# A change to a kernel

A Trainium2 kernel in raw Bass. Each change is traced through the code before it is run; then its result is given, and at the end why.

## The inputs

From the reference program:

~~~python
D_MODEL = 1024
BATCH = 1
SEQ = 512
DEPTH = 1
N_HEADS = 8
HEAD_DIM = 64
V_DIM = 2 * HEAD_DIM
QK_WIDTH = N_HEADS * 2 * HEAD_DIM
ATTN_WIDTH = N_HEADS * V_DIM
Q_BLOCK = 128
SSM_WIDTH = D_MODEL // 2
SSM_GROUP = 16
SSM_GROUPS = SSM_WIDTH // SSM_GROUP
SSM_STATE = 64
DT_MIN = 1e-3
DT_MAX = 1e-1
D_FF = 4 * D_MODEL
N_BUCKETS = 32
MAX_DISTANCE = 128
EPS = 1e-6
IN_WIDTH = 2 * QK_WIDTH + ATTN_WIDTH + SSM_WIDTH + 2 * D_MODEL
SPLITS = [QK_WIDTH, 2 * QK_WIDTH, 2 * QK_WIDTH + ATTN_WIDTH,
          2 * QK_WIDTH + ATTN_WIDTH + SSM_WIDTH,
          2 * QK_WIDTH + ATTN_WIDTH + SSM_WIDTH + D_MODEL]
kernel_name = 'hybrid_diffattn_s5_gated_block'
~~~

The reference program's inputs, by name, type and shape:

~~~text
x: float32 [1, 512, 1024]
g_mix: float32 [1, 1024]
w_in: float32 [1, 1024, 5632]
lambda_q1: float32 [1, 64]
lambda_k1: float32 [1, 64]
lambda_q2: float32 [1, 64]
lambda_k2: float32 [1, 64]
subln_g: float32 [1, 128]
rel_bias: float32 [32, 8]
ssm_a_re: float32 [1, 32, 64]
ssm_a_im: float32 [1, 32, 64]
ssm_log_dt: float32 [1, 32]
ssm_b_re: float32 [1, 32, 64, 16]
ssm_b_im: float32 [1, 32, 64, 16]
ssm_c_re: float32 [1, 32, 16, 64]
ssm_c_im: float32 [1, 32, 16, 64]
ssm_d: float32 [1, 512]
w_glu: float32 [1, 512, 2048]
w_out: float32 [1, 1024, 1024]
g_mlp: float32 [1, 1024]
w1: float32 [1, 1024, 4096]
w2: float32 [1, 4096, 1024]
g_final: float32 [1024]
~~~

## The kernel

This version passes the check below. Parts that the changes do not touch are left out, as marked.

~~~python
import math
from contextlib import ExitStack
import numpy as np
import concourse.bass as bass
from concourse import mybir
from concourse.alu_op_type import AluOpType as ALU
ACT = mybir.ActivationFunctionType
F32 = mybir.dt.float32
F32R = mybir.dt.float32r
P = 128
SEQ, D_MODEL = 512, 1024
N_HEADS, HEAD_DIM, V_DIM = 8, 64, 128
# ... lines 13 to 49 left out
def build(nc, x, g_mix, w_in, lambda_q1, lambda_k1, lambda_q2, lambda_k2, subln_g, rel_bias,
# ... lines 51 to 77 left out
    S = sb("S", [P, 2, PAIRS, CHUNKS])
# ... lines 79 to 160 left out
    ps = ctx.enter_context(nc.psum_tensor("ps", [P, 8, 512], F32))
# ... lines 162 to 197 left out
    qk_copied = sem("qk_copied"); qk_lo_done = sem("qk_lo_done")
    score_ready = sem("score_ready"); first_map = sem("first_map"); score_read = sem("score_read"); nmax_ready = sem("nmax_ready")
    exp_done = sem("exp_done"); att_step = sem("att_step"); wT_ready = sem("wT_ready")
    wT_copied = sem("wT_copied"); pv_done = sem("pv_done"); o_squared = sem("o_squared")
    o_gated = sem("o_gated"); rsub_step = sem("rsub_step"); mixed_done = sem("mixed_done")
    f_relu = sem("f_relu"); f_hi_done = sem("f_hi_done")
    f_sq = sem("f_sq"); f_lo_done = sem("f_lo_done"); out_ready = sem("out_ready"); gained = sem("gained")
    row2_ready = sem("row2_ready"); out_ready_hi = sem("out_ready_hi"); row2_gained = sem("row2_gained")
    row3_middle = sem("row3_middle"); row3_sides = sem("row3_sides")
    block = ctx.enter_context(nc.Block())
    def col_unit(w, c0):
        return w[:, c0:c0 + P].rearrange("(k p) n -> p k n", p=P)
    def row_unit(w, r0, c0):
        return w[r0:r0 + 2 * P, c0:c0 + 512].rearrange("(k p) n -> p k n", p=P)
    def unit_source(u):
        if u < U_V:
            return row_unit(w_in, 256 * u, COL_U)
        if u < U_GA:
            return row_unit(w_in, 256 * ((u - U_V) % 4), COL_V + 512 * ((u - U_V) // 4))
        if u < U_QK:
            return row_unit(w_in, 256 * ((u - U_GA) % 4), COL_GA + 512 * ((u - U_GA) // 4))
        if u < U_GS:
            return col_unit(w_in, ((u - U_QK) % 2) * COL_K + P * ((u - U_QK) // 2))
        if u < U_GLU:
            return row_unit(w_in, 256 * ((u - U_GS) % 4), COL_GS + 512 * ((u - U_GS) // 4))
        if u < U_OUT:
            c = (u - U_GLU) // 2
            return row_unit(w_glu, 256 * ((u - U_GLU) % 2), (1 - c % 2) * D_MODEL + 512 * (c // 2))
        if u < U_MLP:
            return row_unit(w_out, 256 * ((u - U_OUT) % 4), 512 * ((u - U_OUT) // 4))
    NATS = 3 * 12
    def up_source(c, n):
        c0 = 1024 * c + P * n
        return w1[:, c0:c0 + P].rearrange("(k p) n -> p k n", p=P)
    def down_source(c, m):
        x, y = ((0, 0), (0, 1), (1, 1), (1, 0))[m // 2]
        r0 = 1024 * c + 512 * (m % 2)
        rows = w2[r0:r0 + 512, 512 * y:512 * y + 512].rearrange("(k x p) n -> x p k n", x=2, p=P)
        return rows[x]
    def raw_slot(m):
        return raw[:, m, :] if m < RING else raw2[:, m - RING, :]
    def raw_pair(m):
        return raw[:, 2 * m:2 * m + 2, :] if m < 2 else raw2[:, 2 * m - 4:2 * m - 2, :]
    B11, B12, B22, B21 = (raw_pair(m) for m in range(4))
    def raw_landed(eng, c, m, down):
        if m < RING:
            eng.wait_ge(raw_in[m], 16 * (U_MLP // RING + 2 * c + down + 1))
        else:
            eng.wait_ge(raw2_in[m - RING], 16 * (2 * c + down + 1))
    def up_unit(c, n):
        return U_MLP + STEPS * c + n
    def turn_of(c, j):
        return 7 - j if c == LAST_FF and j in (3, 4) else j
    def product_unit(c, j, i):
        return U_MLP + STEPS * c + UPS + 2 * turn_of(c, j) + i
    def product_raw(j, i):
        return (raw_slot(i), raw_slot(6 + i), raw_slot(i), T1_w[:, i, :], raw_slot(2 + i), raw_slot(4 + i),
                raw_slot(6 + i))[j]
    def up_bank(c, n):
        return (6, 7, 0, 1, 6, 7, 6, 7)[n] if c == 0 else 6 + n % 2
    def product_bank(c, j, t):
        if c == LAST_FF and j >= 5:
            return 2 * (j - 5) + t
        return (0, 6, 2, 6, 4, 6, 6)[j] + t
    def product_done(eng, c, j, t):
        if t == 0:
            eng.wait_ge(nat_ready, NATS + PRODUCTS * c + turn_of(c, j) + 1)
        else:
            eng.wait_ge(unit_used, product_unit(c, j, 1) + 1)
    def last_unit(c):
        if c < 2:
            return U_V + 4 * c + 3
        if c < 4:
            return U_GA + 4 * (c - 2) + 3
        if c < 6:
            return U_GS + 4 * (c - 4) + 3
        if c < 10:
            return U_GLU + 2 * (c - 6) + 1
        return U_OUT + 4 * (c - 10) + 3
    def qk_bank(v):
        if v == 1:
# ... lines 279 to 288 stand in the diff
        return ps[:, bank, c0:c0 + P * (i + 1)]
    def paired(n):
        return n < TOK * (N_HEADS - 1)
    def turned_bank(n):
        return B_QK if paired(n) and n % TOK == TOK - 1 else B_WT
    def scores_needed(n):
        return TOK * (n // TOK) + (1, 4, 4, 4)[n % TOK]
    def gate_bank(c, t):
        return (B_QK, B_GATE)[t % 2] if c == 4 else t
    def ut_bank(n):
        return (6, 7, 4, 5)[n]
    def turn_y_bank(k):
        return (5, 6, 7, 4)[k]
    def turn_bank(g, k):
        if g == 2 and k >= 4:
            return k - 4
        return B_T + k % 4
    B_COLS, B_FREE = 7, 6
    def x_turned(p, k):
        return ps[:, k % 4, 256 * (k // 4):256 * (k // 4) + 256]
    def pair_cols(p):
        return slice(256 * p, 256 * p + 256)
    def h_count(g, k):
        return KT * (g + 1) + k + 1 if g else k + 1
    def wait_rows(eng, c, t):
        if t < TOK - 1:
            eng.wait_ge(nat_ready, (TOK - 1) * c + t + 1)
        else:
            eng.wait_ge(unit_used, last_unit(c) + 1)
    @block.sync
    def _(sp):
        def load_x(t):
            sp.dma_start(mixA[:, t, :], x[0, P * t:P * t + P, :]).then_inc(x_in[t], 16)
        def load_raw(u):
            if u >= RING:
                sp.wait_ge(w_lo_done, u - RING + 1)
            dst = raw[:, u % RING, :]
            src = unit_source(u)
            sp.dma_start(dst.rearrange("p (k n) -> p k n", k=src.shape[1]), src).then_inc(raw_in[u % RING], 16)
        def load_bias(h):
            if h >= 2:
                sp.wait_ge(score_read, 2 * TOK * (h - 1))
            else:
                sp.wait_ge(taps_mm, 1)
                sp.wait_ge(frow_done, 16)
            for p0 in range(0, P, SKEW):
                src = bass.AP(frow_dram.tensor, h * SKEW * BIAS_W + P - 1 - p0, [[BIAS_W - 1, SKEW], [1, SEQ]])
                sp.dma_start(bias[p0:p0 + SKEW, h % 2, :], src).then_inc(bias_in[h % 2], 16)
        for p in range(2):
            load_x(2 * p)
            load_x(2 * p + 1)
            load_raw(2 * p)
            load_raw(2 * p + 1)
        for src, dst in ((ssm_log_dt[0].rearrange("(i two) -> i two", two=2), dtt[:, 0, :]),
                         (ssm_a_re[0].rearrange("(i two) s -> i (two s)", two=2), prm[:, 0, :]),
                         (ssm_a_im[0].rearrange("(i two) s -> i (two s)", two=2), prm[:, 1, :])):
            sp.dma_start(dst, src).then_inc(prm_in, 16)
        for src, dst in ((bass.AP(subln_g.tensor, 0, [[0, P], [1, V_DIM]]), gsub[:, :]),
                         (bass.AP(lambda_q1.tensor, 0, [[0, P], [1, HEAD_DIM]]), lamv[:, 0, 0, :]),
                         (bass.AP(lambda_k1.tensor, 0, [[0, P], [1, HEAD_DIM]]), lamv[:, 0, 1, :]),
                         (bass.AP(lambda_q2.tensor, 0, [[0, P], [1, HEAD_DIM]]), lamv[:, 1, 0, :]),
                         (bass.AP(lambda_k2.tensor, 0, [[0, P], [1, HEAD_DIM]]), lamv[:, 1, 1, :]),
                         (rel_bias, rb[:, :]), (onehot, oneh[:, :]),
                         (ssm_b_re[0].rearrange("(i two) s h -> (two s) i h", two=2), b_nat[:, 0, :, :]),
                         (ssm_b_im[0].rearrange("(i two) s h -> (two s) i h", two=2), b_nat[:, 1, :, :]),
                         (ssm_c_re[0].rearrange("(t g) h s -> (g h) t s", g=8), c_nat[:, 0, :, 0, :]),
                         (ssm_c_re[0].rearrange("(t g) h s -> (g h) t s", g=8), c_nat[:, 0, :, 1, :]),
                         (ssm_c_im[0].rearrange("(t g) h s -> (g h) t s", g=8), c_nat[:, 1, :, 0, :]),
                         (ssm_c_im[0].rearrange("(t g) h s -> (g h) t s", g=8), c_nat[:, 1, :, 1, :])):
            sp.dma_start(dst, src).then_inc(consts_in, 16)
        def load_u():
            sp.wait_ge(u_stored, 16)
            for g2 in range(2):
                src = bass.AP(u_dram.tensor, 256 * g2, [[CHUNK * SSM_WIDTH, CHUNKS], [SSM_WIDTH, CHUNK], [1, 256]])
                dst = u_nat[64 * g2:64 * g2 + 64, :, :, :].rearrange("p t i h -> p t (i h)")
                sp.dma_start(dst, src).then_inc(u_loaded, 16)
        def store_taps():
            sp.wait_ge(taps_set, 2 * UT)
            sp.dma_start(taps_dram.rearrange("(b p) n -> p b n", p=P), taps[:, :, :]).then_inc(taps_stored, 16)
        def load_toep():
# ... lines 369 to 516 left out
    def _(act):
# ... lines 518 to 880 left out
        for c0, done in ((512, row3_middle), (768, row3_sides)):
            part = x2[:, TOK - 1, c0:c0 + 256]
            nc.scalar.activation(part, part, ACT.Identity, scale=rstd[:, 2, TOK - 1:TOK]).then_inc(done, 1)
    @block.vector
    def _(dve):
# ... lines 886 to 1491 left out
        for c0, done in ((256, row3_middle), (0, row3_sides)):
            part = x2[:, TOK - 1, c0:c0 + 256]
            STT(out=part, in0=part, scalar=rstd[:, 2, TOK - 1:TOK], in1=gfin[:, c0:c0 + 256],
                op0=ALU.mult, op1=ALU.mult).then_inc(done, 1)
    @block.tensor
    def _(pe):
# ... lines 1498 to 1667 left out
            pe.wait_ge(taps_set, 1)
            for ri in range(2):
                for i in range(PAIRS):
                    for g2 in range(2):
                        half = slice(64 * g2, 64 * g2 + 64)
                        mm = nc.tensor.matmul(ps[half, B_S + 2 * ri + i // 8, 64 * (i % 8):64 * (i % 8) + 64],
                                              BT[:, i, ri, half], UTc[:, i, half], start=True, stop=True,
                                              tile_position=(0, 64 * g2))
                mm.then_inc(drive_mm, 1)
        def readouts(b):
            if b == 0:
                pe.wait_ge(S_turned, 64)
                pe.wait_ge(CL_kept, 2)
                pe.wait_ge(CL_crossed, 32)
                pe.wait_ge(toep_in, 16 * CHUNK)
            pe.wait_ge(score_read, 2 * TOK * (b + 1))
            for i in range(4 * b, 4 * b + 4):
                for g2 in range(2):
                    half = slice(64 * g2, 64 * g2 + 64)
                    nc.tensor.matmul(ps[half, B_Y, P * (i % 4):P * (i % 4) + P], UTc[:, i, half],
                                     toep[:, 2 * i + g2, :], start=True, stop=False, tile_position=(0, 64 * g2))
                for g2 in range(2):
                    half = slice(64 * g2, 64 * g2 + 64)
                    mm = nc.tensor.matmul(ps[half, B_Y, P * (i % 4):P * (i % 4) + P], Sx[:, g2, i, :],
                                          CLx[:, g2, i, :], start=False, stop=True, tile_position=(0, 64 * g2))
            mm.then_inc(y_mm, 1)
        def turn_y():
            pe.wait_ge(y_ordered, TOK)
            pe.wait_ge(y_copied, UT)
            for k in range(UT):
                if turn_y_bank(k) in (B_QK, B_GATE):
                    pe.wait_ge(nat_copied, 5 * TOK)
                else:
                    pe.wait_ge(score_read, 2 * BLOCKS)
                for t in range(TOK):
                    rows = y_rows[:, t, 4 * k:4 * k + 4, :, :].rearrange("p i g h -> p (i g h)")
                    mm = nc.tensor.transpose(ps[:, turn_y_bank(k), P * t:P * t + P], rows, ident[:, :])
                mm.then_inc(y_turned, 1)
        for u in range(U_V, U_QK):
            row_unit_mm(u, (u - U_V) // 4, (u - U_V) % 4, 4, hT_hi, hT_lo, None, 0)
            if u == U_V:
                turn_prm()
                bias_row()
            if u == U_V + 1:
                turn_c()
            if u == U_V + 3:
                turn_u()
            if u == U_BT:
                turn_bl(0)
            if u == U_BT + 1:
                turn_bl(1)
            if u == U_TAPS:
                kernel_taps()
            if u == U_DRIVE:
                drive()
        def qk_part(v, ks):
            u = U_QK + v
            if ks[0] == 0:
                pe.wait_ge(w_lo_done, u + 1)
                if v == 1:
                    pe.wait_ge(nat_copied, 3 * TOK + 1)
                elif v % 2:
                    pe.wait_ge(qk_lo_done, v - 1)
                    pe.wait_ge(score_read, 2 * TOK * (v // 2 - 1) + 4)
                elif v:
                    pe.wait_ge(qk_lo_done, v - 1)
                    if v >= 4:
                        pe.wait_ge(wT_copied, TOK * (v // 2 - 1))
                else:
                    pe.wait_ge(drive_read, 4)
            mm = col_mm(u, qk_bank(v), ks)
            if ks[-1] == KT - 1:
                unit_done(mm)
        for v in range(2):
            qk_part(v, range(KT))
        def scores(h):
            if h == 0:
                pe.wait_ge(nat_copied, 4 * TOK)
                pe.wait_ge(qk_lo_done, 2)
            else:
# ... lines 1748 to 1756 stand in the diff
                if (i, m, part) == (TOK - 1, 1, HI_HI) and 1 <= h <= UT:
                    pe.wait_ge(y_copied, h)
                rows = slice(HEAD_DIM * m, HEAD_DIM * m + HEAD_DIM)
                q = qk_lo(0, h) if part == LO_HI else q_hi[:, h % 2, :]
                k = qk_lo(1, h) if part == HI_LO else k_hi[:, h % 2, :]
                mm = nc.tensor.matmul(score_place(TOK * h + i, m), q[rows, P * i:P * i + P], k[rows, 0:P * (i + 1)],
                                      start=(part == HI_HI), stop=(part == HI_LO))
                if (i, m, part) == (1, 0, HI_LO):
                    mm.then_inc(first_map, 1)
                if (i, m, part) == (0, 0, HI_LO):
                    mm.then_inc(score_ready, 1)
            mm.then_inc(score_ready, 3)
        def turn_w(n):
            pe.wait_ge(att_step, 3 * n + 3)
            i = n % TOK
            if paired(n) and i == TOK - 1:
                pe.wait_ge(qk_lo_done, 2 * (n // TOK) + 3)
            elif n and not (paired(n) and i == 1):
                pe.wait_ge(wT_copied, n)
            c0 = P if paired(n) and i == 1 else 0
            for j in range(i + 1):
                mm = nc.tensor.transpose(ps[:, turned_bank(n), c0 + P * j:c0 + P * j + P], Pm[:, n % 2, 0, P * j:P * j + P],
                                         ident[:, :])
            mm.then_inc(wT_ready, 1)
        def pv(n):
            h, i = n // TOK, n % TOK
            pe.wait_ge(wT_copied, n + 1)
            if i == 0 and h:
                pe.wait_ge(o_gated, TOK * h)
            for j in range(i + 1):
                mm = nc.tensor.matmul(ps[:, B_O, P * i:P * i + P], wT[:, n % 2, P * j:P * j + P],
                                      V[:, j, V_DIM * h:V_DIM * h + V_DIM], start=(j == 0), stop=(j == i))
            mm.then_inc(pv_done, 1)
        def gate_tile(t):
            nat_free(4, t)
            for r in range(4):
                u = U_GS + r
                pe.wait_ge(w_lo_done, u + 1)
                for k2 in range(2):
                    k = 2 * r + k2
                    tc_, wc = slice(P * t, P * t + P), slice(512 * k2, 512 * k2 + 512)
                    mm = mm3(ps[:, gate_bank(4, t), :], hT_hi[:, k, tc_], hT_lo[:, k, tc_], w_hi[:, u % RING, wc],
                             w_lo[:, u % RING, wc], k == 0, k == KT - 1)
                if t == TOK - 1:
                    unit_done(mm)
            if t < TOK - 1:
                mm.then_inc(nat_ready, 1)
        for h in range(N_HEADS - 1):
            a = TOK * h
            if h == 0:
                qk_part(2, range(0, 3))
            scores(h)
            if h:
                pv(a - 2)
                pv(a - 1)
            qk_part(2 * h + 2, range(0 if h else 3, KT))
            turn_w(a)
            turn_w(a + 1)
            qk_part(2 * h + 3, range(KT))
            pv(a)
            pv(a + 1)
            turn_w(a + 2)
            turn_w(a + 3)
            if h < UT:
                readouts(h)
        for n in range(TOK * (N_HEADS - 1), BLOCKS):
            if n % TOK == 0:
                scores(N_HEADS - 1)
                pv(n - 2)
                pv(n - 1)
            gate_tile(n % TOK)
            if n % TOK:
                pv(n - 1)
            turn_w(n)
        row_unit_mm(U_GS + 4, 5, 0, 4, hT_hi, hT_lo, None, 0, range(0, 1))
        pv(BLOCKS - 1)
        row_unit_mm(U_GS + 4, 5, 0, 4, hT_hi, hT_lo, None, 0, range(1, 2))
        turn_y()
        for u in range(U_GS + 4, U_GLU):
            row_unit_mm(u, 5, u - U_GS - 4, 4, hT_hi, hT_lo, None, 0, range(2, TOK) if u == U_GS + 4 else range(TOK))
# ... lines 1837 to 1952 left out
~~~

## The check

Each version is built for the chip and then run in the instruction-level simulator with its race detector on. The run must end, and the outputs must be finite and agree with the reference within bounds. A version can fail by a data race, a semaphore race, a deadlock, NaN or inf, wrong values, a read of memory that it has not written, or a refusal by the build. The simulator fills memory that was never written with NaN and refuses most reads of bytes that still belong to an earlier tile.

## Change 1, to the kernel above

~~~diff
--- before.py
+++ after.py
@@ -279,10 +279,10 @@
             return B_SCORE
         return (B_QK, B_GATE)[v % 2]
     HI_HI, LO_HI, HI_LO = range(3)
-    SCORE_ORDER = ((2, 0, 0), (2, 1, 0), (2, 0, 1), (2, 1, 1), (2, 0, 2), (2, 1, 2),
-                   (1, 0, 0), (0, 1, 0), (0, 1, 1), (1, 0, 1), (0, 1, 2), (1, 0, 2),
-                   (3, 1, 0), (0, 0, 0), (0, 0, 1), (3, 1, 1), (0, 0, 2), (3, 0, 0), (3, 1, 2),
-                   (3, 0, 1), (1, 1, 0), (1, 1, 1), (3, 0, 2), (1, 1, 2))
+    SCORE_ORDER = ((1, 0, 0), (0, 1, 0), (1, 0, 1), (0, 1, 1), (1, 0, 2), (0, 1, 2),
+                   (2, 0, 0), (2, 1, 0), (2, 0, 1), (2, 1, 1), (2, 0, 2), (2, 1, 2),
+                   (1, 1, 0), (0, 0, 0), (1, 1, 1), (0, 0, 1), (1, 1, 2), (0, 0, 2),
+                   (3, 0, 0), (3, 1, 0), (3, 0, 1), (3, 1, 1), (3, 0, 2), (3, 1, 2))
     def score_place(n, m):
         i = n % TOK
         bank, c0 = ((B_SCORE + m, 0), (5, 256 * m), (B_SCORE + m, P), (6 + m, 0))[i]
@@ -1748,9 +1748,9 @@
                 pe.wait_ge(qk_copied, 2 * h + 2)
                 pe.wait_ge(score_read, 2 * TOK * h)
             for i, m, part in SCORE_ORDER:
-                if (i, m, part) == (2, 0, LO_HI):
+                if (i, m, part) == (1, 0, LO_HI):
                     pe.wait_ge(qk_lo_done, 2 * h + 1)
-                if (i, m, part) == (2, 0, HI_LO):
+                if (i, m, part) == (1, 0, HI_LO):
                     pe.wait_ge(qk_lo_done, 2 * h + 2)
                 if (i, m, part) == (1, 1, HI_HI):
                     pe.wait_ge(first_map, h + 1)
~~~

### Trace

1. The diff, hunk by hunk.
- Hunk 1 reorders the 24 entries of `SCORE_ORDER`. It touches score banks `B_SCORE`, `B_SCORE+1`, 5, 6 and 7, and moves the issue points of the `first_map` and `score_ready` increments and the `y_copied` wait.
- Hunk 2 moves the two in-loop `qk_lo_done` waits from block 2, map 0 to block 1, map 0.

2. Coverage: the new list has four blocks, two maps and three parts, 24 distinct triples. Each (i, m) meets parts 0, 1, 2 in that order, so `start=(part == HI_HI)` and `stop=(part == HI_LO)` still open and close every group.

3. Do two open groups share a bank? `score_place` gives block 0 `(B_SCORE + m, 0)`, block 1 `(5, 256 * m)`, block 2 `(B_SCORE + m, P)` and block 3 `(6 + m, 0)`. The first six entries alternate bank 5 and `B_SCORE+1`; the next six alternate `B_SCORE` and `B_SCORE+1`, after (0,1) has closed. Then bank 5 alternates with `B_SCORE`, after (1,0) and (2,0) have closed; then 6 with 7. No `start` clears the written bits of an unfinished sum, which is the zero-region hazard the Trainium skill's PSUM page describes.

4. Do row tiles collide? `rows` is 0–63 for m=0 and 64–127 for m=1. Only bank 5 receives both maps. (1,0,HI_LO) increments `first_map` at entry 5, and (1,1,HI_HI) at entry 13 waits `first_map >= h + 1`. That wait closes the question within one head.

5. Are low operands read too early? The first LO_HI is (1,0,1), with the wait for `2 * h + 1`; the first HI_LO is (1,0,2), with the wait for `2 * h + 2`. Both precede all other users of those parts, so the operands are covered.

6. Can a score reader meet a PE write? `scores_needed` gives 1 for block 0. The first `score_ready` increment is on (0,0,HI_LO), entry 18, after (0,1) has finished. Only banks 6 and 7 are written afterwards, so the block 0 reads in `B_SCORE+m` are undisturbed. The last increment of 3 sits on (3,1,2); PE matmuls complete in order, so it covers the rest. The `y_copied` wait still precedes the first (3,1) write.

7. What does the first matmul now overwrite? Formerly (2,0,0) wrote `B_SCORE`, and bank 5 was first written at entry 7, after (2,0,HI_LO) had waited `qk_lo_done >= 2 * h + 2`. Now (1,0,0) writes bank 5 first. For h=0 the preamble waits `qk_lo_done >= 2`. For h=1 it waits only `qk_copied >= 4` and `score_read >= 8`; the waits `qk_lo_done >= 3` and `>= 4` come at entries 3 and 5.

8. Is bank 5 a projection bank? The constants' lines are left out. The waits identify it: `qk_part` for odd v from 3 on uses `B_GATE` and waits `score_read >= 2 * TOK * (v // 2 - 1) + 4`. At v=3 this is 4, two reads each for blocks 0 and 1 of head 0. Such a wait fits a bank shared with block 1, whose bank is 5; even v has no such wait. `turn_y_bank(k) in (B_QK, B_GATE)` over banks 5, 6, 7, 4 is consistent with this.

9. Does producing the low part still read that bank? The producer's body is left out, but `qk_part` waits `qk_lo_done >= v - 1` before rewriting the bank of v-2: at v=5, count 4 means v=3 is finished. `turn_w` likewise waits `qk_lo_done >= 2 * (n // TOK) + 3` before taking `B_QK`. These guards treat `qk_lo_done`, rather than `qk_copied`, as the release of the projection bank.

10. Trip h=1: v=3 left its product in bank 5. `qk_copied >= 4` reports its high copy, while its low part can still be reading bank 5. The new (1,0,0) then writes columns 0–255 there. `score_read >= 8` reports head 0 score reads, and no printed line ties it to the v=3 low part. Trip h=4 has the same gap with v=9, and h=7 with v=15. The Trainium skill's PSUM page says two engines on one bank and quadrant collide, and that the hardware does not stall.

11. The remaining waits create no new cycle: `y_copied` comes after the first `score_ready`, and `qk_lo_done` depends on projections already issued. Wrong values could follow from overwriting the low producer's input, but the unordered accesses are met first.

12. Forecast: a data race on bank 5 from head 1, between the first block 1 score matmul and the low-part read of the odd projection. The residual doubt is the unseen bank constants and producer order.

Verdict before the run: it fails with a data race (chance of passing: 8 in 100).

### Result

The version failed with a data race.

~~~text
PsumBankConflict: PSUM bank conflict (core 0): PE WRITE(ps) and the earlier DVE READ(ps) both use PSUM bank 5, partitions 0-31, and nothing orders them: the earlier instruction is DVE instruction #275 and engine PE is only synchronized with DVE instructions through #274.
Prior Instruction I-2345 : DVE TensorTensor wait:S[qk_copied]>=4 out=[dt.float32r@k_lo_111_set+512:[[1024, 128], [1, 512]]] in=[dt.float32@ps_set+2560:[[4096, 128], [1, 512]], dt.float32@k_hi_64_set+512:[[1024, 128], [1, 512]]] op=AluOpType.subtract  update:S[qk_lo_done]++1
Current Instruction I-4674 :  PE Matmult wait:S[score_read]>=8 out=[dt.float32@ps_set+2560:[[4096, 128], [1, 256]]] in=[dt.float32r@k_hi_64_set+512:[[1024, 64], [1, 256]], dt.float32r@q_hi_63_set+640:[[1024, 64], [1, 128]]] start_tensor_calc=True stop_tensor_calc=False tile_size=(64, 128) tile_position=(0, 0) 
~~~

## Trying a fix

Steps 7 to 10 found this: PE's `start=True` matmul after `score_read` >= 8 opens head 1 on bank 5 while DVE #275, making `qk_lo_done` 4, still reads it. One wait for `2 * h + 2` must precede (1,0,HI_HI). The `y_copied` wait now likewise follows (3,0); it moves too, B_Y likely being 6 or 7.

~~~diff
--- before.py
+++ after.py
@@ -1749,11 +1749,9 @@
                 pe.wait_ge(score_read, 2 * TOK * h)
             for i, m, part in SCORE_ORDER:
-                if (i, m, part) == (1, 0, LO_HI):
-                    pe.wait_ge(qk_lo_done, 2 * h + 1)
-                if (i, m, part) == (1, 0, HI_LO):
+                if (i, m, part) == (1, 0, HI_HI):
                     pe.wait_ge(qk_lo_done, 2 * h + 2)
                 if (i, m, part) == (1, 1, HI_HI):
                     pe.wait_ge(first_map, h + 1)
-                if (i, m, part) == (TOK - 1, 1, HI_HI) and 1 <= h <= UT:
+                if (i, m, part) == (TOK - 1, 0, HI_HI) and 1 <= h <= UT:
                     pe.wait_ge(y_copied, h)
                 rows = slice(HEAD_DIM * m, HEAD_DIM * m + HEAD_DIM)
~~~

Count 4 at head 1 includes DVE #275, so its read of bank 5 ends before the first score write; the same count covers both low operands. No new cycle is expected: the kernel that passed also waited for this count, and for `y_copied`, before its first `score_ready` of the head. The remaining risk is a left-out reader in another bank that relied on the old order, which the first race hid. Chance of passing: 88 in 100.

The patched version passed the check.

The run confirms on the simulator, not on a chip, that the early `2 * h + 2` wait cures the reported fault. The change's order stays, but the first four matmuls can no longer overlap the end of the odd projection's low part. Moving the `y_copied` wait rests on a guess at the left-out `B_Y`: it is surplus by one matmul if that bank is 7, and no run tested it alone.

## Why change 1 failed

The rule comes from the code and the message: a projection bank is released by `qk_lo_done`, because the low part is formed from it after the high copy that `qk_copied` reports. For head h, the odd unit `2 * h + 1` is covered by the count `2 * h + 2`.

Before the change, block 2 went first, in `B_SCORE` and `B_SCORE+1`, and bank 5 was reached at entry 7, after both waits. The preceding head's last `turn_w` cannot stand in for them: it waits for `2 * h + 1`, one short.

A chip is exposed too (not run). The Trainium skill's PSUM page says that a TensorE write and a VectorE read on one bank and quadrant at the same time collide, unarbitrated; a write landing before the read also replaces the input of `k_lo`.

The trace in hindsight. The forecast was right. Step 7 found the uncovered first write and step 10 followed it to the collision at h=1.

Steps 8 and 9 rested on left-out lines: that `B_GATE` is bank 5 and that the low producer reads PSUM were inferred from the waits. The message settles both for this read. Step 10 also names h=4 and h=7; the waits that open `scores` have the same form for h=1 to 7, and only h=1 was reported.

Step 6 checked the `y_copied` wait against (3,1) alone. In the changed order (3,0) comes one entry before that wait, whereas the original order had both after it. The patched version moves the wait ahead of both; whether bank 6 needed it depends on the left-out `B_Y`.

To carry over. When matmuls are reordered around waits that are tied to named entries, find the first write to each PSUM bank in the new order and check that a wait that covers the previous contents' last reader comes before it. A semaphore for an earlier copy out of that bank is not that wait.
